# A change to a kernel

A Trainium2 kernel in Tile. Each change is traced through the code before it is run; then its result is given, and at the end why.

## The inputs

From the reference program:

~~~python
D_MODEL = 1024
BATCH = 1
SEQ = 512
DEPTH = 1
GRID_W = 64
N_Q_HEADS = 16
N_KV_HEADS = 4
HEAD_DIM = 64
ROPE_THETA = 10000.0
Q_BLOCK = 128
SSD_EXPAND = 2
D_INNER = SSD_EXPAND * D_MODEL
SSD_HEAD_DIM = 64
N_SSD_HEADS = D_INNER // SSD_HEAD_DIM
N_SSD_GROUPS = 4
D_STATE = 128
D_CONV = 5
CHUNK = 128
D_FF = 4 * D_MODEL
EPS = 1e-6
ATTN_Q_DIM = N_Q_HEADS * HEAD_DIM
ATTN_KV_DIM = N_KV_HEADS * HEAD_DIM
CONV_DIM = D_INNER + 2 * N_SSD_GROUPS * D_STATE
D_IN_PROJ = ATTN_Q_DIM + 2 * ATTN_KV_DIM + CONV_DIM + D_INNER + 2 * N_SSD_HEADS + 2 * D_MODEL
DEPTH_2 = 2
N_A = max(1, DEPTH_2 // 2)
N_B = DEPTH_2 - N_A
D_RNN = 1280
RNN_BLOCKS = 10
RNN_BW = D_RNN // RNN_BLOCKS
CONV_WIDTH = 4
LRU_C = 8.0
N_HEADS = 8
QK_NOPE = 128
QK_ROPE = 64
V_DIM = 128
KV_RANK = 256
Q_RANK = 384
ATTN_SCALE = (QK_NOPE + QK_ROPE) ** -0.5
_drawn_inputs = setup_inputs
def setup_inputs(seed=0):
    out = dict(first_inputs(seed))
    for name, value in second_inputs(seed + 1).items():
        if name != "x":
            out[name + "_2"] = value
    return out
def setup_inputs(seed=0):
    import zlib
    import numpy as np
    out = dict(_drawn_inputs(seed))
    spreads = {}
    factors = {'norm1_w': 8.0,
     'norm2_w': 5.822,
     'q_norm_w': 8.0,
     'k_norm_w': 8.0,
     'conv_b': 8.0,
     'ssd_D': 8.0,
     'ssd_norm_w': 8.0,
     'norm_a_2': 4.027,
     'b_rg_2': 8.0,
     'b_ig_2': 8.0,
     'norm_kv_2': 8.0,
     'kv_norm_2': 8.0,
     'norm_b_2': 8.0,
     'q_norm_2': 8.0,
     'final_norm_2': 2.839}
    for name, (base, spread) in spreads.items():
        noise = np.random.default_rng([zlib.crc32(name.encode()), seed]).standard_normal(out[name].shape)
        drawn = base * np.exp(spread * noise) if base else spread * noise
        out[name] = __import__('jax').numpy.asarray(drawn.astype(out[name].dtype))
    for name, factor in factors.items():
        out[name] = (out[name] * factor).astype(out[name].dtype)
    return out
~~~

## The kernel

This version passes the check below. Parts that the changes do not touch are left out, as marked.

~~~python
from contextlib import ExitStack, contextmanager
import concourse.bass as bass
import concourse.tile as tile
from concourse import mybir
F32 = mybir.dt.float32
F32R = mybir.dt.float32r
AF = mybir.ActivationFunctionType
ALU = mybir.AluOpType
AX = mybir.AxisListType
PSUM = bass.MemoryType.PSUM
T = 512
NT = 4
# ... lines 13 to 27 stand in the diff
        self.stack = []
        self.lo_n = 0
    @contextmanager
    def phase(self, nt=0, nbig=0, side="left"):
        i = self.nm("p")
        with ExitStack() as st:
            def pool(n, bufs):
                return st.enter_context(self.tc.tile_pool(name=n + i, bufs=bufs, side=side, reuse_waits="tile"))
            p = {"sm": pool("sm", 2), "c": pool("c", 1)}
            if nt:
                p["t"] = pool("t", nt)
            if nbig:
                p["big"] = pool("big", nbig)
            self.stack.append(p)
            yield
            self.stack.remove(p)
    def pool(self, k):
        return next(p[k] for p in reversed(self.stack) if k in p)
    def nm(self, s):
        self.n += 1
        return f"{s}{self.n}"
    def c(self, shape, name, dt=F32):
        return self.pool("c").tile(shape, dt, name=name, tag=name)
    def t(self, name="t", dt=F32, shape=(128, 512)):
        return self.pool("t").tile(list(shape), dt, tag="t", name=self.nm(name))
    def big(self, name, dt=F32):
        return self.pool("big").tile([128, 8, 512], dt, tag="big", name=self.nm(name))
    def ps(self, shape=(128, 512), name="px"):
        return self.px.tile(list(shape), F32, tag="px", name=self.nm(name))
    def pm(self, shape=(128, 512), name="pm"):
        return self.mm.tile(list(shape), F32, tag="mm", name=self.nm(name))
    def small(self, shape, tag, dt=F32, bufs=2):
        return self.pool("sm").tile(list(shape), dt, tag=tag, name=self.nm(tag), bufs=bufs)
    def dump(self, name, ap):
        if name in self.dbg:
            self.nc.sync.dma_start(out=self.dbg[name], in_=ap)
    def weight(self, ap):
        nc = self.nc
        n = 1
        for s in ap.shape[1:]:
            n *= s
        raw = self.wr.tile([128, 1024], F32, tag="wr", name=self.nm("wr"))
        hi = self.wh.tile([128, 1024], F32R, tag="wh", name=self.nm("wh"))
        lo = self.wl.tile([128, 1024], F32R, tag="wl", name=self.nm("wl"))
        v = [x[:, :n].rearrange("p (k m) -> p k m", k=ap.shape[1]) for x in (raw, hi, lo)]
        nc.sync.dma_start(out=v[0], in_=ap)
        nc.scalar.copy(out=hi[:, :n], in_=raw[:, :n])
        self.lo_n += 1
        eng = nc.gpsimd if self.lo_n % 3 == 0 else nc.vector
        eng.tensor_tensor(out=lo[:, :n], in0=raw[:, :n], in1=r32(hi[:, :n]), op=ALU.subtract)
        return v[1], v[2]
    def split(self, hi, lo, src, eng=None):
        self.nc.scalar.copy(out=hi, in_=src)
        (eng or self.nc.vector).tensor_tensor(out=lo, in0=src, in1=r32(hi), op=ALU.subtract)
    def mm3(self, out, lh, ll, rh, rl, start, stop):
        m = self.nc.tensor.matmul
# ... lines 84 to 106 stand in the diff
    def gemm_tm(self, blocks, lhs, evac, n):
        for b, blk in enumerate(blocks):
            pss = [self.pm() for _ in range(NT)]
            tot = sum(ap.shape[1] for ap in blk)
            k0 = 0
            for ap in blk:
                wh, wl = self.weight(ap)
                for t in range(NT):
                    for kk in range(ap.shape[1]):
                        lh, ll = lhs(k0 + kk)
                        s = slice(t * 128, t * 128 + 128)
                        self.mm3(pss[t][:, :n], lh[:, s], ll[:, s], wh[:, kk], wl[:, kk],
                                 k0 + kk == 0, k0 + kk == tot - 1)
                k0 += ap.shape[1]
# ... lines 121 to 137 stand in the diff
        x = self.c(shape, name + "_s")
        (eng or self.nc.sync).dma_start(out=x, in_=self.a[name] if src is None else src)
        return x
    def mod_tiles(self, js):
        nc = self.nc
        for j in js:
            w = self.wr.tile([128, 1024], F32, tag="wr", name=self.nm("wada"))
            nc.sync.dma_start(out=w, in_=self.a["w_ada"][j])
            nc.vector.scalar_tensor_tensor(out=w, in0=w, scalar=1.0, in1=self.cs, op0=ALU.mult,
                                           op1=ALU.mult, accum_out=self.modc[:, j:j + 1])
    def transpose_norm(self, xt, rs, outs):
        nc = self.nc
        for t in range(NT):
# ... lines 151 to 153 left out
            for kg in range(2):
                p = self.ps((128, 4, 128), "pt")
                for k in range(4):
                    kk = kg * 4 + k
# ... lines 158 to 167 left out
    def token_stats(self, x, t, dst, d=1024):
        nc = self.nc
        j = self.small([128, 1024], "xn")
        ss = self.small([128, 1], "ss", bufs=4)
        nc.scalar.activation(out=j, in_=x, func=AF.Square, accum_out=ss)
        self.rstd(ss, d, None, out=dst)
# ... lines 174 to 179 left out
        nc.vector.reciprocal(out=z, in_=z)
# ... lines 181 to 189 left out
        self.modc = self.c([128, 48], "modc")
        self.bada = self.load("b_ada", [128, 48])
        self.n1 = self.load("norm1_w", [128, 8])
        self.n2 = self.load("norm2_w", [128, 8])
    def block1_start(self):
# ... lines 195 to 198 left out
        th = self.small([128, 1024], "xn")
        nc.scalar.activation(out=th, in_=cb, func=AF.Tanh, scale=0.5)
        nc.vector.scalar_tensor_tensor(out=self.cs, in0=th, scalar=1.0, in1=cb, op0=ALU.add, op1=ALU.mult)
        nc.vector.tensor_scalar(out=self.cs, in0=self.cs, scalar1=0.5, scalar2=None, op0=ALU.mult)
    def mod_cols(self, j0, n):
        s = slice(j0, j0 + n)
# ... lines 205 to 226 stand in the diff
        nc, a = self.nc, self.a
        self.convw = self.load("conv_w", [128, 24, 5])
        self.convb = self.load("conv_b", [128, 24])
        for x in (self.convw, self.convb):
# ... lines 231 to 234 left out
        acol = self.load("A_log", [128, 1])
        nc.scalar.activation(out=acol, in_=acol, func=AF.Exp)
# ... lines 237 to 243 stand in the diff
        nc.vector.tensor_copy(out=self.sel, in_=sel0)
        self.csb = self.c([128, 512], "csb", F32R)
        self.tk1 = self.c([128, 4, 128], "tk1")
        self.tk2 = self.c([128, 4, 128], "tk2")
        self.dcy = self.c([128, 2, 64], "dcy")
        def evac(m, ps):
            x = self.t("dtx")
            nc.scalar.activation(out=x, in_=ps, func=AF.Identity, bias=dtb)
            dt = self.t("dt")
            self.softplus(dt, x, [self.t("sp"), self.t("sp"), self.t("sp")])
            av = self.t("av")
            nc.vector.tensor_scalar(out=av, in0=dt, scalar1=acol, scalar2=None, op0=ALU.mult)
# ... lines 256 to 262 stand in the diff
                nc.vector.tensor_copy(out=cs[p:p + 32], in_=inc[p:p + 32])
                nc.vector.memset(cs[p + 32:p + 64, :, 0:1], 0.0)
                nc.vector.tensor_copy(out=cs[p + 32:p + 64, :, 1:128], in_=inc[p + 32:p + 64, :, 0:127])
# ... lines 266 to 282 left out
            for src, dst in ((dv, self.tk1), (t2, self.tk2)):
                p = self.ps((128, 4, 128))
                for c in range(4):
                    nc.tensor.transpose(out=p[:, c], in_=src[:, c], identity=self.ident)
                nc.scalar.copy(out=dst, in_=p)
            p = self.ps((128, 2, 64))
            for c in (1, 2):
# ... lines 290 to 321 stand in the diff
                nc.tensor.transpose(out=p[:, c], in_=xsT[i][:, c * 128:c * 128 + 128], identity=self.ident)
            nc.scalar.copy(out=xtm[:, :, i * 128:i * 128 + 128], in_=p)
        Btm = self.t("Btm", shape=(128, 4, 128))
        p = self.ps((128, 4, 128))
# ... lines 326 to 331 stand in the diff
            nc.tensor.matmul(p[:, c], lhsT=BT[:, s], rhs=CT[:, s], start=True, stop=True)
        cb = []
        for i in range(2):
# ... lines 335 to 361 stand in the diff
                eo = hb(self.tk2[:, cc, 64 + o:64 + o + 8])
                if cc in seen:
                    y = self.t("yo")
                    nc.vector.tensor_tensor(out=v8(y), in0=v8(p), in1=eo, op=ALU.mult)
                    nc.gpsimd.tensor_tensor(out=yoff[:, cc], in0=yoff[:, cc], in1=y, op=ALU.add)
# ... lines 367 to 379 stand in the diff
                h = g * 8 + j * 2 + hh
                pf = self.ps((128, 4, 128), "pf")
                pg = self.ps((128, 4, 128), "pg")
                for p, s in ((pf, h), (pg, 32 + h)):
                    nc.tensor.matmul(p.rearrange("p c l -> p (c l)"), lhsT=self.sel[:, s:s + 1].to_broadcast([128, 128]),
# ... lines 385 to 387 left out
                for c in range(4):
                    k = self.tk1[:, c]
                    nc.scalar.activation(out=e[:, c], in_=pg[:, c], func=AF.Identity, scale=-1.0,
                                         bias=k[:, 32 + h:33 + h])
                    nc.vector.scalar_tensor_tensor(out=e[:, c], in0=pf[:, c], scalar=k[:, h:h + 1], in1=e[:, c],
                                                   op0=ALU.subtract, op1=ALU.min)
                    nc.scalar.activation(out=w[:, c], in_=cb[1][:, c], func=AF.Identity, scale=k[:, 96 + h:97 + h])
                    nc.vector.scalar_tensor_tensor(out=w[:, c], in0=cb[0][:, c], scalar=k[:, 64 + h:65 + h],
                                                   in1=w[:, c], op0=ALU.mult, op1=ALU.add)
# ... lines 397 to 402 stand in the diff
                nc.tensor.matmul(y[:, s], lhsT=yoff[:, c, j * 128:j * 128 + 128], rhs=self.ident, start=True,
                                 stop=False, skip_group_check=True)
                for hh in range(2):
                    nc.tensor.matmul(y[64 * hh:64 * hh + 64, s], lhsT=xtm[:, c, (j * 2 + hh) * 64:(j * 2 + hh) * 64 + 64],
                                     rhs=Ms[hh][:, c], start=False, stop=True, skip_group_check=True)
            i = g * 4 + j
# ... lines 409 to 460 stand in the diff
        nc.vector.tensor_reduce(out=nmax, in_=p, axis=AX.X, op=ALU.max, negate=True)
        e = self.t("pr")
        s = self.small([128, 1], "psum", bufs=4)
        nc.scalar.activation(out=e[:, :n], in_=p, func=AF.Exp, bias=nmax, accum_out=s)
        nc.vector.reciprocal(out=s, in_=s)
        if half:
            nc.vector.tensor_scalar(out=e[:, :n], in0=e[:, :n], scalar1=s, scalar2=0.5, op0=ALU.mult, op1=ALU.mult)
# ... lines 468 to 478 stand in the diff
            A = self.c([128, 4, 64], nme + "A")
            B = self.c([128, 4, 64], nme + "B")
            for o, src, i in ((A, cos, 0), (B, sin, 1)):
# ... lines 482 to 570 stand in the diff
                self.split(mh[:, m], ml[:, m], th)
            self.gemm_cm([[a["w_attn_out"][m]]], lambda k: (oh[:, k], ol[:, k]), evac)
# ... lines 573 to 586 left out
    def residual_setup(self):
        nc, a = self.nc, self.a
        xb = self.big("x")
        xv = xb.rearrange("p a b -> p (a b)").rearrange("p (t d) -> p t d", t=NT)
        for t in range(NT):
            nc.sync.dma_start(out=xv[:, t], in_=a["x"][t])
        self.xv = xv
# ... lines 594 to 604 left out
    def mlp(self):
        nc, a, xv = self.nc, self.a, self.xv
        rs = self.c([128, NT], "rs2")
# ... lines 608 to 612 left out
        hh, hl = self.big("h2", F32R), self.big("h2", F32R)
        self.transpose_norm(lambda t: xv[:, t], lambda t: rs[:, t:t + 1], [(g2, self.modc[:, 24:32], hh, hl)])
        for ch in range(4):
            rt = []
            def evac(m, ps):
                r = self.t("r")
                nc.scalar.activation(out=r, in_=ps, func=AF.Relu)
                nc.gpsimd.tensor_tensor(out=r, in0=r, in1=r, op=ALU.mult)
                hi, lo = self.t("rh", F32R), self.t("rl", F32R)
                self.split(hi, lo, r)
                rt.append((hi, lo))
            self.gemm_cm([[a["w_mlp1"][ch * 8 + m]] for m in range(8)], lambda k: (hh[:, k], hl[:, k]), evac,
                         halves=4 if ch == 0 else 0)
# ... lines 626 to 628 left out
    def rglru(self):
        nc, a = self.nc, self.a
        xv = self.xv
        rs = self.c([128, NT], "rsa")
# ... lines 633 to 635 left out
        hh, hl = self.big("ha", F32R), self.big("ha", F32R)
# ... lines 637 to 650 left out
        nc.vector.tensor_scalar(out=spn, in0=sp, scalar1=-4.0, scalar2=None, op0=ALU.mult)
        rhs = lambda k: (hh[:, k], hl[:, k])
# ... lines 653 to 658 stand in the diff
                def evac(m, ps):
                    pad = self.pool("sm").tile([128, 516], F32, tag="pad", name=self.nm("pad"))
                    nc.gpsimd.memset(pad[:, 0:3], 0.0)
                    nc.scalar.copy(out=pad[:, 3:515], in_=ps)
                    nc.vector.tensor_scalar(out=xb, in0=pad[:, 0:512], scalar1=cw[:, i, 0:1], scalar2=col(cb),
                                            op0=ALU.mult, op1=ALU.add)
                    for j in range(1, 4):
                        nc.vector.scalar_tensor_tensor(out=xb, in0=pad[:, j:j + 512], scalar=cw[:, i, j:j + 1],
                                                       in1=xb, op0=ALU.mult, op1=ALU.add)
# ... lines 668 to 670 left out
                pr, pi = self.ps(), self.ps()
                nc.tensor.matmul(pr, lhsT=wg[:, 0], rhs=xb, start=True, stop=True)
                nc.tensor.matmul(pi, lhsT=wg[:, 1], rhs=xb, start=True, stop=True)
                th, ti, ty = self.t("thr"), self.t("thi"), self.t("ty")
                nc.scalar.activation(out=th, in_=pr, func=AF.Tanh, scale=0.5, bias=col(br))
                nc.scalar.activation(out=ti, in_=pi, func=AF.Tanh, scale=0.5, bias=col(bi))
                nc.scalar.activation(out=ty, in_=th, func=AF.Tanh, scale=col(spp), bias=col(spp))
# ... lines 678 to 686 stand in the diff
                    nc.scalar.activation(out=s, in_=ps, func=AF.Tanh, scale=0.5)
# ... lines 688 to 695 stand in the diff
                nc.vector.tensor_tensor(out=vv[j], in0=vv[j], in1=sg[j], op=ALU.mult)
                hi, lo = self.t("yh", F32R), self.t("yl", F32R)
                self.split(hi, lo, vv[j])
                yT.append((hi, lo))
# ... lines 700 to 704 left out
    def rope(self, dst_hi, dst_lo, src, cos, sin, nh):
# ... lines 706 to 708 left out
        m1 = self.t("rp", shape=(128, nh, 64))
        m2 = self.t("rp", shape=(128, nh, 64))
# ... lines 711 to 718 left out
    def mla_in(self):
        nc, a = self.nc, self.a
        xv = self.xv
        keep = self.stack[-2]["t"]
        def kt(name):
            return keep.tile([128, 512], F32R, tag="t", name=self.nm(name))
        rs = self.c([128, NT], "rsb")
# ... lines 726 to 733 left out
        kh, kl = self.big("hk", F32R), self.big("hk", F32R)
# ... lines 735 to 768 left out
        self.kr = []
# ... lines 770 to 786 left out
    def mla(self):
        nc, a, xv, ckT, cqT, kr = self.nc, self.a, self.xv, self.ckT, self.cqT, self.kr
# ... lines 789 to 796 left out
        for half in range(2):
# ... lines 798 to 817 left out
            for hh in range(4):
# ... lines 819 to 839 left out
                for kt in range(4):
# ... lines 841 to 845 left out
                    ph, pl = self.t("ph", F32R), self.t("pl", F32R)
# ... lines 847 to 864 left out
def emit(tc, a, out, dbg=None, stages=("b1", "b2")):
    with ExitStack() as ctx:
        b = Build(tc, ctx, a, out, dbg)
        tail = ctx.enter_context(ExitStack())
        with b.phase():
            b.setup()
            if "b1" in stages:
                b.mod_setup()
                with ExitStack() as A:
                    A.enter_context(b.phase(nbig=3))
                    b.block1_start()
# ... lines 876 to 893 stand in the diff
                    b.mh, b.ml = b.big("mh", F32R), b.big("ml", F32R)
                    b.merge()
# ... lines 896 to 900 left out
            else:
                tail.enter_context(b.phase(nbig=1, side="right"))
                xb = b.big("x")
# ... lines 904 to 953 left out
    ws = i["w_ssd_out"][0].reshape(4, 4, 128, 4, 2, 128)
# ... lines 955 to 988 left out
    th = f(10000.0)
# ... lines 990 to 1014 left out
~~~

## The check

Each version is built for the chip and then run in the instruction-level simulator with its race detector on. The run must end, and the outputs must be finite and agree with the reference within bounds. A version can fail by a data race, a semaphore race, a deadlock, NaN or inf, wrong values, a read of memory that it has not written, or a refusal by the build. The simulator fills memory that was never written with NaN and refuses most reads of bytes that still belong to an earlier tile. Tile gives a tile its slot at its first write; tiles of one tag take their slots in the order in which the code first writes them, while other ready work may be reordered; a deadlock over slots is found when the kernel is built.

## Change 1, to the kernel above

~~~diff
--- before.py
+++ after.py
@@ -13,15 +13,18 @@
 EPS = 1e-6
 SCALE_B = (128 + 64) ** -0.5
 NEG = -1.0e30
+WB = 3
+NSSD = 34
+NATT = 17
 def r32(ap):
     return ap.bitcast(F32)
 class Build:
     def __init__(self, tc, ctx, a, out, dbg=None):
         self.tc, self.nc, self.a, self.out, self.dbg = tc, tc.nc, a, out, dbg or {}
         enter = ctx.enter_context
-        self.wr = enter(tc.tile_pool(name="wr", bufs=4))
-        self.wh = enter(tc.tile_pool(name="wh", bufs=4))
-        self.wl = enter(tc.tile_pool(name="wl", bufs=4))
+        self.wr = enter(tc.tile_pool(name="wr", bufs=WB))
+        self.wh = enter(tc.tile_pool(name="wh", bufs=WB))
+        self.wl = enter(tc.tile_pool(name="wl", bufs=WB))
         self.mm = enter(tc.tile_pool(name="mm", bufs=4, space=PSUM))
         self.px = enter(tc.tile_pool(name="px", bufs=4, space=PSUM))
         self.n = 0
@@ -84,23 +87,28 @@
         m(out, lhsT=lh, rhs=rh, start=start, stop=False)
         m(out, lhsT=lh, rhs=rl, start=False, stop=False)
         m(out, lhsT=ll, rhs=rh, start=False, stop=stop)
-    def gemm_cm(self, blocks, rhs, evac, halves=0):
+    def gemm_cm(self, blocks, rhs, evac, halves=0, kouter=0):
         m = 0
         while m < len(blocks):
-            n = min(halves, len(blocks) - m) if m == 0 and halves else 1
+            n = min(halves or kouter, len(blocks)) if m == 0 and (halves or kouter) else 1
             pss = [self.pm() for _ in range(n)]
-            ws = [[self.weight(ap) for ap in blocks[m + i]] for i in range(n)]
-            cuts = [(0, 256), (256, 512)] if n > 1 else [(0, 512)]
+            ws = []
+            for i in range(n):
+                w = []
+                for ap in blocks[m + i]:
+                    wh, wl = self.weight(ap)
+                    w += [(wh[:, kk], wl[:, kk]) for kk in range(ap.shape[1])]
+                ws.append(w)
+            kt = len(ws[0])
+            cuts = [(0, 256), (256, 512)] if n > 1 and halves else [(0, 512)]
+            ks = [[k] for k in range(kt)] if n > 1 and kouter else [range(kt)]
             for c0, c1 in cuts:
-                for i in range(n):
-                    k = 0
-                    tot = sum(ap.shape[1] for ap in blocks[m + i])
-                    for (wh, wl), ap in zip(ws[i], blocks[m + i]):
-                        for kk in range(ap.shape[1]):
+                for kr in ks:
+                    for i in range(n):
+                        for k in kr:
                             rh, rl = rhs(k)
-                            self.mm3(pss[i][:, c0:c1], wh[:, kk], wl[:, kk], rh[:, c0:c1], rl[:, c0:c1],
-                                     k == 0, k == tot - 1)
-                            k += 1
+                            self.mm3(pss[i][:, c0:c1], ws[i][k][0], ws[i][k][1], rh[:, c0:c1], rl[:, c0:c1],
+                                     k == 0, k == kt - 1)
             for i in range(n):
                 evac(m + i, pss[i])
             m += n
@@ -121,17 +129,19 @@
                 if k0 == tot:
                     for t in range(NT):
                         evac(b, t, pss[t][:, :n])
-    def rstd(self, ss, d, tag, out=None, bias=None):
-        nc = self.nc
-        shape = list(ss.shape)
-        r = self.small(shape, tag) if out is None else out
-        nc.scalar.activation(out=r, in_=ss, func=AF.Sqrt, scale=1.0 / d, bias=self.eps)
-        nc.vector.reciprocal(out=r, in_=r)
+    def rstd(self, ss, d, tag, out=None):
+        g = self.nc.gpsimd
+        r = self.small(list(ss.shape), tag) if out is None else out
+        g.tensor_scalar(out=r, in0=ss, scalar1=1.0 / d, scalar2=EPS, op0=ALU.mult, op1=ALU.add)
+        g.tensor_tensor(out=r, in0=r, in1=self.mhalf.to_broadcast(list(ss.shape)) if len(ss.shape) == 2 else
+                        self.mhalf.unsqueeze(2).to_broadcast(list(ss.shape)), op=ALU.pow)
         return r
     def setup(self):
         nc, a = self.nc, self.a
         self.eps = self.c([128, 1], "eps")
         nc.vector.memset(self.eps, EPS)
+        self.mhalf = self.c([128, 1], "mhalf")
+        nc.vector.memset(self.mhalf, -0.5)
         self.ident = self.c([128, 128], "ident")
         nc.sync.dma_start(out=self.ident, in_=a["k_ident"])
     def load(self, name, shape, src=None, eng=None):
@@ -205,22 +215,31 @@
         self.nc.vector.tensor_tensor(out=self.modc[:, s], in0=self.modc[:, s], in1=self.bada[:, s], op=ALU.add)
     def norm1(self):
         nc, a = self.nc, self.a
+        rs = self.c([128, NT], "rs1")
         xb = self.big("x")
         xv = xb.rearrange("p a b -> p (a b)").rearrange("p (t d) -> p t d", t=NT)
-        rs = self.c([128, NT], "rs1")
         for t in range(NT):
             nc.sync.dma_start(out=xv[:, t], in_=a["x"][t])
+        for t in range(NT):
             self.token_stats(xv[:, t], t, rs[:, t:t + 1])
-        js = []
+            nc.vector.tensor_scalar(out=xv[:, t], in0=xv[:, t], scalar1=rs[:, t:t + 1], scalar2=None, op0=ALU.mult)
+        self.g1 = self.c([128, 8], "g1")
         for k in range(8):
-            js += [8 + k, k]
-        self.mod_tiles(js)
-        self.mod_cols(0, 16)
-        self.g1 = self.c([128, 8], "g1")
-        nc.vector.scalar_tensor_tensor(out=self.g1, in0=self.modc[:, 8:16], scalar=1.0, in1=self.n1,
-                                       op0=ALU.add, op1=ALU.mult)
-        self.transpose_norm(lambda t: xv[:, t], lambda t: rs[:, t:t + 1],
-                            [(self.g1, self.modc[:, 0:8], self.hh, self.hl)])
+            p = self.ps()
+            for t in range(NT):
+                nc.tensor.transpose(out=p[:, t * 128:t * 128 + 128], in_=xv[:, t, k * 128:k * 128 + 128],
+                                    identity=self.ident)
+            xt = self.t("xt")
+            nc.scalar.copy(out=xt, in_=p)
+            self.mod_tiles([8 + k, k])
+            j = slice(k, k + 9, 8)
+            nc.vector.tensor_tensor(out=self.modc[:, j], in0=self.modc[:, j], in1=self.bada[:, j], op=ALU.add)
+            g = self.g1[:, k:k + 1]
+            nc.vector.scalar_tensor_tensor(out=g, in0=self.modc[:, 8 + k:9 + k], scalar=1.0, in1=self.n1[:, k:k + 1],
+                                           op0=ALU.add, op1=ALU.mult)
+            nc.vector.tensor_scalar(out=xt, in0=xt, scalar1=g, scalar2=self.modc[:, k:k + 1], op0=ALU.mult,
+                                    op1=ALU.add)
+            self.split(self.hh[:, k], self.hl[:, k], xt, eng=nc.gpsimd)
     def h(self, k):
         return self.hh[:, k], self.hl[:, k]
     def ssd_setup(self):
@@ -237,7 +256,7 @@
         nc.vector.tensor_scalar(out=acol, in0=acol, scalar1=-1.0, scalar2=None, op0=ALU.mult)
         sgn = self.load("k_sgn", [128, 1])
         self.tri = self.load("k_tri", [128, 2, 128])
-        self.ones = self.c([128, 512], "ones")
+        self.ones = self.c([128, 128], "ones")
         nc.vector.memset(self.ones, 1.0)
         sel0 = self.load("k_sel", [128, 64])
         self.sel = self.c([128, 64], "sel", F32R)
@@ -256,7 +275,7 @@
             inc = self.t("inc", shape=(128, 4, 128))
             for c in range(4):
                 s = slice(c * 128, c * 128 + 128)
-                nc.vector.tensor_tensor_scan(out=inc[:, c], data0=self.ones[:, s], data1=av[:, s], initial=0.0,
+                nc.vector.tensor_tensor_scan(out=inc[:, c], data0=self.ones, data1=av[:, s], initial=0.0,
                                              op0=ALU.mult, op1=ALU.add)
             cs = self.t("csx", shape=(128, 4, 128))
             for p in (0, 64):
@@ -290,32 +309,53 @@
                 nc.tensor.matmul(p[:, c - 1], lhsT=e4[:, c:c + 1].to_broadcast([128, 128]),
                                  rhs=self.ident[:, 0:64], start=True, stop=True)
             nc.scalar.copy(out=self.dcy, in_=p)
-        self.gemm_cm([[a["w_dt"][0]]], self.h, evac)
-        self.dump("tk1", self.tk1)
-        self.dump("tk2", self.tk2)
-    def ssd_group(self, g):
-        nc, a = self.nc, self.a
-        tiles = [g * 4 + i for i in range(4)] + [16 + g, 20 + g]
-        res = []
-        def conv(m, ps):
-            m = tiles[m]
-            pad = self.pool("sm").tile([128, 516], F32, tag="pad", name=self.nm("pad"))
-            nc.gpsimd.memset(pad[:, 0:2], 0.0)
-            nc.gpsimd.memset(pad[:, 514:516], 0.0)
-            nc.scalar.copy(out=pad[:, 2:514], in_=ps)
-            acc = self.t("acc")
-            nc.vector.tensor_scalar(out=acc, in0=pad[:, 0:512], scalar1=self.convw[:, m, 0:1],
-                                    scalar2=self.convb[:, m:m + 1], op0=ALU.mult, op1=ALU.add)
-            for j in range(1, 5):
-                nc.vector.scalar_tensor_tensor(out=acc, in0=pad[:, j:j + 512], scalar=self.convw[:, m, j:j + 1],
-                                               in1=acc, op0=ALU.mult, op1=ALU.add)
-            th = self.t("th")
-            nc.scalar.activation(out=th, in_=acc, func=AF.Tanh)
-            nc.vector.scalar_tensor_tensor(out=th, in0=th, scalar=1.0, in1=acc, op0=ALU.add, op1=ALU.mult)
-            res.append(th)
-        self.gemm_cm([[a["w_xbc"][m]] for m in tiles], self.h, conv)
-        xsT, BT, CT = res[:4], res[4], res[5]
-        xtm = self.pool("sm").tile([128, 4, 512], F32, tag="m8", name=self.nm("xtm"), bufs=3)
+        self.dt_product = lambda: self.gemm_cm([[a["w_dt"][0]]], self.h, evac)
+    def conv(self, m, ps):
+        nc = self.nc
+        pad = self.pool("sm").tile([128, 516], F32, tag="pad", name=self.nm("pad"))
+        nc.gpsimd.memset(pad[:, 0:2], 0.0)
+        nc.gpsimd.memset(pad[:, 514:516], 0.0)
+        nc.scalar.copy(out=pad[:, 2:514], in_=ps)
+        acc = self.t("acc")
+        nc.vector.tensor_scalar(out=acc, in0=pad[:, 0:512], scalar1=self.convw[:, m, 0:1],
+                                scalar2=self.convb[:, m:m + 1], op0=ALU.mult, op1=ALU.add)
+        for j in range(1, 5):
+            nc.vector.scalar_tensor_tensor(out=acc, in0=pad[:, j:j + 512], scalar=self.convw[:, m, j:j + 1],
+                                           in1=acc, op0=ALU.mult, op1=ALU.add)
+        th = self.t("th")
+        nc.scalar.activation(out=th, in_=acc, func=AF.Tanh)
+        nc.vector.scalar_tensor_tensor(out=th, in0=th, scalar=1.0, in1=acc, op0=ALU.add, op1=ALU.mult)
+        return th
+    def xbc(self, g, i, kouter=0):
+        tiles = [g * 4 + k for k in range(4)] + [16 + g, 20 + g]
+        i = i if isinstance(i, list) else [i]
+        self.gemm_cm([[self.a["w_xbc"][tiles[k]]] for k in i], self.h,
+                     lambda m, ps: self.xb[g].append(self.conv(tiles[i[m]], ps)), kouter=kouter)
+    def z(self, g, j):
+        nc = self.nc
+        def evac(m, ps):
+            th = self.t("zt")
+            nc.scalar.activation(out=th, in_=ps, func=AF.Tanh, scale=0.5)
+            nc.vector.scalar_tensor_tensor(out=th, in0=th, scalar=1.0, in1=ps, op0=ALU.add, op1=ALU.mult)
+            self.zt[g, j] = th
+        self.gemm_cm([[self.a["w_z"][g * 4 + j]]], self.h, evac)
+    def ssd_out(self, g, mp):
+        nc = self.nc
+        wh, wl = self.weight(self.a["w_ssd_out"][g * 4 + mp])
+        for mi in range(2):
+            ps = self.pm()
+            for k in range(4):
+                hi, lo = self.ssdT[g][k]
+                self.mm3(ps, wh[:, mi * 4 + k], wl[:, mi * 4 + k], hi, lo, k == 0, k == 3)
+            dst = self.accS[:, mp * 2 + mi]
+            if g == 0:
+                nc.scalar.copy(out=dst, in_=ps)
+            else:
+                nc.vector.tensor_tensor(out=dst, in0=dst, in1=ps, op=ALU.add)
+    def ssd_core(self, g):
+        nc = self.nc
+        xsT, BT, CT = self.xb[g][:4], self.xb[g][4], self.xb[g][5]
+        xtm = self.pool("sm").tile([128, 4, 512], F32, tag="xtm", name=self.nm("xtm"), bufs=1)
         for i in range(4):
             p = self.ps((128, 4, 128))
             for c in range(4):
@@ -326,6 +366,7 @@
         for c in range(4):
             nc.tensor.transpose(out=p[:, c], in_=BT[:, c * 128:c * 128 + 128], identity=self.ident)
         nc.scalar.copy(out=Btm, in_=p)
+        yield
         p = self.ps((128, 4, 128))
         for c in range(4):
             s = slice(c * 128, c * 128 + 128)
@@ -335,27 +376,29 @@
             x = self.t("cb", shape=(128, 4, 128))
             nc.vector.tensor_tensor(out=x, in0=p, in1=self.tri[:, i:i + 1].to_broadcast([128, 4, 128]), op=ALU.mult)
             cb.append(x)
-        yoff = self.pool("sm").tile([128, 4, 512], F32, tag="m8", name=self.nm("yoff"), bufs=3)
+        yoff = self.pool("sm").tile([128, 4, 512], F32, tag="yoff", name=self.nm("yoff"), bufs=1)
         def hb(ap):
             return ap.unsqueeze(2).to_broadcast([128, 8, 64])
         def v8(ap):
             return ap.rearrange("p (h d) -> p h d", h=8)
         seen = set()
-        for d, order in ((0, (0, 1, 2)), (1, (3, 2, 1))):
-            prev = None
-            for c in order:
+        prev = {}
+        for step in range(3):
+            for d in range(2):
+                c = step if d == 0 else 3 - step
                 xw = self.t("xw")
                 o = 32 * d + g * 8
                 nc.vector.tensor_tensor(out=v8(xw), in0=v8(xtm[:, c]), in1=hb(self.tk2[:, c, o:o + 8]), op=ALU.mult)
                 p = self.ps()
                 nc.tensor.matmul(p, lhsT=Btm[:, c], rhs=xw, start=True, stop=True)
                 st = self.t("st")
-                if prev is None:
+                if step == 0:
                     nc.scalar.copy(out=st, in_=p)
                 else:
-                    nc.vector.tensor_tensor(out=v8(st), in0=v8(prev), in1=hb(self.dcy[:, c - 1, o:o + 8]), op=ALU.mult)
+                    nc.gpsimd.tensor_tensor(out=v8(st), in0=v8(prev[d]), in1=hb(self.dcy[:, c - 1, o:o + 8]),
+                                            op=ALU.mult)
                     nc.vector.tensor_tensor(out=st, in0=st, in1=p, op=ALU.add)
-                prev = st
+                prev[d] = st
                 cc = c + 1 if d == 0 else c - 1
                 p = self.ps()
                 nc.tensor.matmul(p, lhsT=CT[:, cc * 128:cc * 128 + 128], rhs=st, start=True, stop=True)
@@ -367,13 +410,8 @@
                 else:
                     nc.vector.tensor_tensor(out=v8(yoff[:, cc]), in0=v8(p), in1=eo, op=ALU.mult)
                     seen.add(cc)
-        zt = {}
-        def zevac(m, ps):
-            th = self.t("zt")
-            nc.scalar.activation(out=th, in_=ps, func=AF.Tanh, scale=0.5)
-            nc.vector.scalar_tensor_tensor(out=th, in0=th, scalar=1.0, in1=ps, op0=ALU.add, op1=ALU.mult)
-            zt[m] = th
-        ssdT = []
+                yield
+        out = self.ssdT[g] = []
         for j in range(4):
             Ms = []
             for hh in range(2):
@@ -397,6 +435,7 @@
                 nc.scalar.activation(out=e, in_=e, func=AF.Exp)
                 nc.gpsimd.tensor_tensor(out=e, in0=e, in1=w, op=ALU.mult)
                 Ms.append(e)
+            yield
             y = self.ps()
             for c in range(4):
                 s = slice(c * 128, c * 128 + 128)
@@ -409,52 +448,67 @@
             yd = self.t("yd")
             nc.vector.scalar_tensor_tensor(out=yd, in0=xsT[j], scalar=self.ssdD[:, i:i + 1], in1=y, op0=ALU.mult,
                                            op1=ALU.add)
-            self.gemm_cm([[a["w_z"][i]]], self.h, lambda m, ps: zevac(j, ps))
-            nc.vector.scalar_tensor_tensor(out=yd, in0=yd, scalar=0.5, in1=zt[j], op0=ALU.mult, op1=ALU.mult)
-            sq = self.t("sq")
+            nc.vector.scalar_tensor_tensor(out=yd, in0=yd, scalar=0.5, in1=self.zt.pop((g, j)), op0=ALU.mult,
+                                           op1=ALU.mult)
             if i == 0:
                 nc.scalar.activation(out=self.ssacc, in_=yd, func=AF.Square)
             else:
+                sq = self.t("sq")
                 nc.scalar.activation(out=sq, in_=yd, func=AF.Square)
                 nc.gpsimd.tensor_tensor(out=self.ssacc, in0=self.ssacc, in1=sq, op=ALU.add)
             hi, lo = self.t("yh", F32R), self.t("yl", F32R)
             nw = self.ssdn[:, i:i + 1]
             nc.scalar.activation(out=hi, in_=yd, func=AF.Identity, scale=nw)
             nc.vector.scalar_tensor_tensor(out=lo, in0=yd, scalar=nw, in1=r32(hi), op0=ALU.mult, op1=ALU.subtract)
-            ssdT.append((hi, lo))
-            if "yssd" in self.dbg:
-                nc.sync.dma_start(out=self.dbg["yssd"][:, i], in_=yd)
-        for mp in range(4):
-            wh, wl = self.weight(a["w_ssd_out"][g * 4 + mp])
-            for mi in range(2):
-                ps = self.pm()
-                for k in range(4):
-                    self.mm3(ps, wh[:, mi * 4 + k], wl[:, mi * 4 + k], ssdT[k][0], ssdT[k][1], k == 0, k == 3)
-                dst = self.accS[:, mp * 2 + mi]
-                if g == 0:
-                    nc.scalar.copy(out=dst, in_=ps)
-                else:
-                    nc.vector.tensor_tensor(out=dst, in0=dst, in1=ps, op=ALU.add)
+            out.append((hi, lo))
+            yield
     def ssd(self):
         nc, a = self.nc, self.a
         self.ssacc = self.c([128, 512], "ssacc")
+        self.xb = [[] for _ in range(4)]
+        self.zt, self.ssdT = {}, {}
+        self.xbc(0, [0, 1, 2, 3], kouter=4)
+        self.dt_product()
+        self.xbc(0, [4, 5])
+        gts = []
         for g in range(4):
-            self.ssd_group(g)
-            self.mod_tiles(list(range(16 + 8 * g, 24 + 8 * g)))
-        self.mod_cols(16, 32)
+            fill = []
+            so = [lambda mp=mp: self.ssd_out(g - 1, mp) for mp in range(4)] if g else []
+            zs = [lambda j=j: self.z(g, j) for j in range(4)]
+            if g < 3:
+                xs = [lambda i=i: self.xbc(g + 1, i) for i in range(6)]
+            else:
+                xs = [lambda m=m: self.gate_tile(8 + m, gts) for m in range(6)]
+            fill = so + [xs[0], zs[0], xs[1], zs[1], xs[2], zs[2], xs[3], zs[3], xs[4], xs[5]]
+            core = list(range(15))
+            n = 0
+            for step, _ in enumerate(self.ssd_core(g)):
+                while n < len(fill) and n * 13 <= (step + 1) * len(fill):
+                    fill[n]()
+                    n += 1
+            while n < len(fill):
+                fill[n]()
+                n += 1
+        for m in range(6, 8):
+            self.gate_tile(8 + m, gts)
+        for mp in range(4):
+            self.ssd_out(3, mp)
         R = self.t("R")
         p = self.ps()
-        nc.tensor.matmul(p, lhsT=self.ones[:, 0:128], rhs=self.ssacc, start=True, stop=True)
+        nc.tensor.matmul(p, lhsT=self.ones, rhs=self.ssacc, start=True, stop=True)
         nc.scalar.activation(out=R, in_=p, func=AF.Sqrt, scale=1.0 / 2048, bias=self.eps)
         nc.vector.reciprocal(out=R, in_=R)
         acc = self.accS
-        def evac(m, ps):
-            th = self.t("gt")
-            nc.scalar.activation(out=th, in_=ps, func=AF.Tanh, scale=0.5)
-            nc.vector.scalar_tensor_tensor(out=acc[:, m], in0=th, scalar=1.0, in1=acc[:, m], op0=ALU.add, op1=ALU.mult)
+        for m in range(8):
             nc.gpsimd.tensor_tensor(out=acc[:, m], in0=acc[:, m], in1=R, op=ALU.mult)
-        self.gemm_cm([[a["w_gate"][8 + m]] for m in range(8)], self.h, evac)
+            nc.vector.scalar_tensor_tensor(out=acc[:, m], in0=gts[m], scalar=1.0, in1=acc[:, m], op0=ALU.add,
+                                           op1=ALU.mult)
         self.dump("accS", acc)
+    def gate_tile(self, m, out, t=None):
+        th = (t or self.t)("gt")
+        self.gemm_cm([[self.a["w_gate"][m]]], self.h,
+                     lambda i, ps: self.nc.scalar.activation(out=th, in_=ps, func=AF.Tanh, scale=0.5))
+        out.append(th)
     def softmax_tile(self, p, n, half=False):
         nc = self.nc
         nmax = self.small([128, 1], "nmax", bufs=4)
@@ -468,11 +522,11 @@
         else:
             nc.vector.tensor_scalar(out=e[:, :n], in0=e[:, :n], scalar1=s, scalar2=None, op0=ALU.mult)
         return e
-    def attention(self):
+    def attn_tables(self):
         nc, a = self.nc, self.a
         cos = self.load("k_cos1", [128, 4, 64])
         sin = self.load("k_sin1", [128, 4, 64])
-        tab = {}
+        self.tab = {}
         for nme in ("q", "k"):
             w = self.c([128, 2, 64], nme + "nw")
             nc.sync.dma_start(out=w, in_=a[nme + "_norm_w"].unsqueeze(0).to_broadcast([128, 2, 64]))
@@ -482,89 +536,118 @@
                 nc.vector.tensor_tensor(out=o, in0=src, in1=w[:, i:i + 1].to_broadcast([128, 4, 64]), op=ALU.mult)
                 if nme == "q":
                     nc.vector.tensor_scalar(out=o, in0=o, scalar1=0.125, scalar2=None, op0=ALU.mult)
-            tab[nme] = (A, B)
-        oh, ol = self.oh, self.ol
-        for g in range(4):
-            qkv = self.pool("sm").tile([128, 4, 384], F32, tag="qkv", name=self.nm("qkv"), bufs=2)
-            self.gemm_tm([[a["w_qkv"][g, i] for i in range(4)]], self.h,
-                         lambda b, t, ps: nc.scalar.copy(out=qkv[:, t], in_=ps), 384)
-            ss = self.small([128, 4, 5], "ss5")
+            self.tab[nme] = (A, B)
+    def qkv(self, g):
+        nc, a = self.nc, self.a
+        qkv = self.pool("sm").tile([128, 4, 384], F32, tag="qkv", name=self.nm("qkv"), bufs=2)
+        self.gemm_tm([[a["w_qkv"][g, i] for i in range(4)]], self.h,
+                     lambda b, t, ps: nc.scalar.copy(out=qkv[:, t], in_=ps), 384)
+        yield
+        ss = self.small([128, 4, 5], "ss5")
+        for t in range(NT):
+            sq = self.small([128, 320], "sq")
+            nc.scalar.activation(out=sq, in_=qkv[:, t, 0:320], func=AF.Square)
+            nc.vector.tensor_reduce(out=ss[:, t], in_=sq.rearrange("p (h d) -> p h d", h=5), axis=AX.X, op=ALU.add)
+        rs = self.rstd(ss, 64, "rs5")
+        vv = self.t("v", F32R, (128, 4, 128))
+        self.split(vv[:, :, 0:64], vv[:, :, 64:128], qkv[:, :, 320:384])
+        for t in range(NT):
+            xq = qkv[:, t, 0:320].rearrange("p (h d) -> p h d", h=5)
+            nc.vector.tensor_tensor(out=xq, in0=xq, in1=rs[:, t].unsqueeze(2).to_broadcast([128, 5, 64]),
+                                    op=ALU.mult)
+        yield
+        def stack(st):
+            p = self.ps()
             for t in range(NT):
-                sq = self.small([128, 320], "sq")
-                nc.scalar.activation(out=sq, in_=qkv[:, t, 0:320], func=AF.Square)
-                nc.vector.tensor_reduce(out=ss[:, t], in_=sq.rearrange("p (h d) -> p h d", h=5), axis=AX.X, op=ALU.add)
-            rs = self.rstd(ss, 64, "rs5")
-            vv = self.t("v", F32R, (128, 4, 128))
-            self.split(vv[:, :, 0:64], vv[:, :, 64:128], qkv[:, :, 320:384])
-            stk, kst = [], []
+                nc.tensor.transpose(out=p[:, t * 128:t * 128 + 128], in_=r32(st[:, t]), identity=self.ident)
+            q = self.t("stk", F32R)
+            nc.scalar.copy(out=q, in_=p)
+            return q
+        stk, kst = [], []
+        for h in (4, 0, 1, 2, 3):
+            A, B = self.tab["k" if h == 4 else "q"]
+            m1 = self.small([128, 4, 64], "m1", bufs=3)
+            m2 = self.small([128, 4, 64], "m2", bufs=3)
+            x = qkv[:, :, h * 64:h * 64 + 64]
+            x5 = x.rearrange("p t (f r e) -> p t f r e", f=2, r=2)
+            B5 = B.rearrange("p t (f r e) -> p t f r e", f=2, r=2)
+            o5 = m2.rearrange("p t (f r e) -> p t f r e", f=2, r=2)
+            nc.vector.tensor_tensor(out=m1, in0=x, in1=A, op=ALU.mult)
+            for r in range(2):
+                nc.vector.tensor_tensor(out=o5[:, :, :, r], in0=x5[:, :, :, 1 - r], in1=B5[:, :, :, r], op=ALU.mult)
+            nc.vector.tensor_tensor(out=m1, in0=m1, in1=m2, op=ALU.add)
+            st = self.t("st", F32R, (128, 4, 128))
+            if h < 4:
+                self.split(st[:, :, 0:64], st[:, :, 64:128], m1)
+                stk.append(stack(st))
+            else:
+                sl = self.t("st", F32R, (128, 4, 128))
+                self.split(st[:, :, 0:64], sl[:, :, 0:64], m1)
+                for x in (st, sl):
+                    nc.scalar.copy(out=x[:, :, 64:128], in_=r32(x[:, :, 0:64]))
+                    kst.append(stack(x))
+            yield
+        self.qk[g] = (stk, kst, vv)
+    def heads(self, g):
+        nc = self.nc
+        stk, (kh, kl), vv = self.qk.pop(g)
+        def scores(h):
+            pr = []
             for t in range(NT):
-                xq = qkv[:, t, 0:320].rearrange("p (h d) -> p h d", h=5)
-                nc.vector.tensor_tensor(out=xq, in0=xq, in1=rs[:, t].unsqueeze(2).to_broadcast([128, 5, 64]),
-                                        op=ALU.mult)
-            def stack(st):
+                p = self.ps()
+                s = slice(t * 128, t * 128 + 128)
+                nc.tensor.matmul(p, lhsT=stk[h][:, s], rhs=kh, start=True, stop=False)
+                nc.tensor.matmul(p, lhsT=stk[h][:, s], rhs=kl, start=False, stop=True)
+                pr.append(self.softmax_tile(p, 512))
+            return pr
+        nxt = scores(0)
+        yield
+        for h in range(4):
+            pr = nxt
+            if h < 3:
+                nxt = scores(h + 1)
+                yield
+            po = self.ps()
+            for kt in range(4):
                 p = self.ps()
                 for t in range(NT):
-                    nc.tensor.transpose(out=p[:, t * 128:t * 128 + 128], in_=r32(st[:, t]), identity=self.ident)
-                q = self.t("stk", F32R)
-                nc.scalar.copy(out=q, in_=p)
-                return q
-            for h in (4, 0, 1, 2, 3):
-                A, B = tab["k" if h == 4 else "q"]
-                m1 = self.small([128, 4, 64], "m1", bufs=3)
-                m2 = self.small([128, 4, 64], "m2", bufs=3)
-                x = qkv[:, :, h * 64:h * 64 + 64]
-                x5 = x.rearrange("p t (f r e) -> p t f r e", f=2, r=2)
-                B5 = B.rearrange("p t (f r e) -> p t f r e", f=2, r=2)
-                o5 = m2.rearrange("p t (f r e) -> p t f r e", f=2, r=2)
-                nc.vector.tensor_tensor(out=m1, in0=x, in1=A, op=ALU.mult)
-                for r in range(2):
-                    nc.vector.tensor_tensor(out=o5[:, :, :, r], in0=x5[:, :, :, 1 - r], in1=B5[:, :, :, r], op=ALU.mult)
-                nc.vector.tensor_tensor(out=m1, in0=m1, in1=m2, op=ALU.add)
-                st = self.t("st", F32R, (128, 4, 128))
-                if h < 4:
-                    self.split(st[:, :, 0:64], st[:, :, 64:128], m1)
-                    stk.append(stack(st))
-                else:
-                    sl = self.t("st", F32R, (128, 4, 128))
-                    self.split(st[:, :, 0:64], sl[:, :, 0:64], m1)
-                    for x in (st, sl):
-                        nc.scalar.copy(out=x[:, :, 64:128], in_=r32(x[:, :, 0:64]))
-                        kst.append(stack(x))
-            kh, kl = kst
-            for h in range(4):
-                pr = []
-                for t in range(NT):
-                    p = self.ps()
-                    s = slice(t * 128, t * 128 + 128)
-                    nc.tensor.matmul(p, lhsT=stk[h][:, s], rhs=kh, start=True, stop=False)
-                    nc.tensor.matmul(p, lhsT=stk[h][:, s], rhs=kl, start=False, stop=True)
-                    pr.append(self.softmax_tile(p, 512))
-                po = self.ps()
-                for kt in range(4):
-                    p = self.ps()
-                    for t in range(NT):
-                        nc.tensor.transpose(out=p[:, t * 128:t * 128 + 128], in_=pr[t][:, kt * 128:kt * 128 + 128],
-                                            identity=self.ident)
-                    ph, pl = self.t("ph", F32R), self.t("pl", F32R)
-                    self.split(ph, pl, p)
-                    nc.tensor.matmul(po, lhsT=vv[:, kt], rhs=ph, start=kt == 0, stop=False)
-                    nc.tensor.matmul(po, lhsT=vv[:, kt], rhs=pl, start=False, stop=kt == 3)
-                if h % 2 == 0:
-                    of = self.t("of")
-                d = slice(64 * (h % 2), 64 * (h % 2) + 64)
-                e = slice(64 * (1 - h % 2), 64 * (1 - h % 2) + 64)
-                nc.scalar.copy(out=of[d], in_=po[e])
-                nc.vector.tensor_tensor(out=of[d], in0=of[d], in1=po[d], op=ALU.add)
-                if h % 2 == 1:
-                    m = g * 2 + h // 2
-                    self.split(oh[:, m], ol[:, m], of)
+                    nc.tensor.transpose(out=p[:, t * 128:t * 128 + 128], in_=pr[t][:, kt * 128:kt * 128 + 128],
+                                        identity=self.ident)
+                ph, pl = self.t("ph", F32R), self.t("pl", F32R)
+                self.split(ph, pl, p)
+                nc.tensor.matmul(po, lhsT=vv[:, kt], rhs=ph, start=kt == 0, stop=False)
+                nc.tensor.matmul(po, lhsT=vv[:, kt], rhs=pl, start=False, stop=kt == 3)
+            if h % 2 == 0:
+                of = self.t("of")
+            d = slice(64 * (h % 2), 64 * (h % 2) + 64)
+            e = slice(64 * (1 - h % 2), 64 * (1 - h % 2) + 64)
+            nc.scalar.copy(out=of[d], in_=po[e])
+            nc.vector.tensor_tensor(out=of[d], in0=of[d], in1=po[d], op=ALU.add)
+            if h % 2 == 1:
+                m = g * 2 + h // 2
+                self.split(self.oh[:, m], self.ol[:, m], of)
+            yield
+    def attention(self, gt):
+        self.attn_tables()
+        self.qk = {}
+        self.gts = []
+        for _ in self.qkv(0):
+            pass
+        for g in range(4):
+            nxt = self.qkv(g + 1) if g < 3 else iter(())
+            k = 0
+            for _ in self.heads(g):
+                next(nxt, None)
+                if k % 4 == 1:
+                    self.gate_tile(len(self.gts), self.gts, gt)
+                k += 1
+            for _ in nxt:
+                pass
     def merge(self):
         nc, a = self.nc, self.a
         oh, ol, acc, mh, ml = self.oh, self.ol, self.accS, self.mh, self.ml
         for m in range(8):
-            th = self.t("gt")
-            self.gemm_cm([[a["w_gate"][m]]], self.h,
-                         lambda i, ps: nc.scalar.activation(out=th, in_=ps, func=AF.Tanh, scale=0.5))
+            th = self.gts[m]
             def evac(i, ps):
                 nc.vector.scalar_tensor_tensor(out=th, in0=th, scalar=1.0, in1=ps, op0=ALU.add, op1=ALU.mult)
                 nc.vector.tensor_tensor(out=th, in0=th, in1=acc[:, m], op=ALU.add)
@@ -653,6 +736,7 @@
         yT = []
         for i0 in range(0, 10, 5):
             av, vv, ib, sg = [], [], [], []
+            v5 = self.pool("sm").tile([128, 5, 512], F32, tag="v5", name=self.nm("v5"), bufs=1)
             for i in range(i0, i0 + 5):
                 col = lambda x: x[:, i:i + 1]
                 xb = self.t("xb")
@@ -678,9 +762,9 @@
                 nc.scalar.activation(out=th, in_=th, func=AF.Exp, scale=col(spn), bias=col(spn))
                 nc.vector.scalar_tensor_tensor(out=ti, in0=ti, scalar=1.0, in1=xb, op0=ALU.add, op1=ALU.mult)
                 nc.gpsimd.tensor_tensor(out=xb, in0=th, in1=th, op=ALU.mult)
-                nc.vector.scalar_tensor_tensor(out=ty, in0=xb, scalar=1.0, in1=ty, op0=ALU.add, op1=ALU.mult)
+                nc.vector.scalar_tensor_tensor(out=v5[:, i - i0], in0=xb, scalar=1.0, in1=ty, op0=ALU.add, op1=ALU.mult)
                 av.append(th)
-                vv.append(ty)
+                vv.append(v5[:, i - i0])
                 ib.append(ti)
                 s = self.t("sg")
                 def gevac(m, ps):
@@ -688,8 +772,7 @@
                     nc.vector.scalar_tensor_tensor(out=s, in0=s, scalar=1.0, in1=ps, op0=ALU.add, op1=ALU.mult)
                 self.gemm_cm([[a["w_in_a"][10 + i]]], rhs, gevac)
                 sg.append(s)
-            for j in range(5):
-                nc.scalar.activation(out=vv[j], in_=vv[j], func=AF.Sqrt, scale=1.0 / 16.0)
+            nc.scalar.activation(out=v5, in_=v5, func=AF.Sqrt, scale=1.0 / 16.0)
             for j in range(5):
                 nc.vector.tensor_tensor(out=vv[j], in0=vv[j], in1=ib[j], op=ALU.mult)
                 nc.vector.tensor_tensor_scan(out=vv[j], data0=av[j], data1=vv[j], initial=0.0, op0=ALU.mult, op1=ALU.add)
@@ -876,18 +959,21 @@
                     b.hh, b.hl, b.accS = b.big("hh", F32R), b.big("hl", F32R), b.big("accS")
                     with b.phase(nt=8, nbig=1):
                         b.norm1()
-                    with b.phase(nt=28):
+                    with b.phase(nt=NSSD):
                         b.ssd_setup()
                         b.ssd()
                     O = A.enter_context(ExitStack())
-                    O.enter_context(b.phase(nbig=2))
+                    O.enter_context(b.phase(nbig=2, nt=8))
                     b.oh, b.ol = b.big("oh", F32R), b.big("ol", F32R)
-                    with b.phase(nt=19):
-                        b.attention()
+                    gt = lambda n, p=b.pool("t"): p.tile([128, 512], F32, tag="t", name=b.nm(n))
+                    with b.phase(nt=NATT):
+                        b.attention(gt)
                     tail.enter_context(b.phase(nbig=1, side="right"))
                     b.residual_setup()
                     G = ExitStack()
-                    G.enter_context(b.phase(nt=5, side="right"))
+                    G.enter_context(b.phase(nt=3, side="right"))
+                    b.mod_tiles(list(range(16, 48)))
+                    b.mod_cols(16, 32)
                     b.gate_rows()
                     M = ExitStack()
                     M.enter_context(b.phase(nbig=2, side="right"))
~~~

### Trace

1. The diff, hunk by hunk.
- Constants `WB = 3`, `NSSD = 34`, `NATT = 17`; pools `wr`, `wh`, `wl` go from 4 to 3 slots.
- `gemm_cm`: a flat weight list per block, optional `kouter`; PSUM tag `mm`.
- `rstd`: moved to GpSimd with `pow` and a new `mhalf`.
- `norm1`: scales `xv` in place, transposes per k, and calls `mod_tiles` per k.
- `ones` shrinks to [128,128].
- SSD: split into `conv`, `xbc`, `z`, `ssd_out` and the generator `ssd_core`; tag `m8` becomes `xtm` and `yoff`, one slot each.
- `ssd`: fills products between yields and collects `gts`.
- Attention: `qkv` and `heads` become generators, interleaved; gates go to a `t` pool of 8 in the O phase.
- `merge` reads `self.gts`.
- `rglru`: one `v5` tile and one Sqrt.
- `emit`: new slot counts, and `mod_tiles(16..47)` moved after attention.

2. Weights. Does `xbc(0, [0,1,2,3], kouter=4)` stall with 3 slots? Four `wh` tiles are written, and the fourth needs `wh[0]` released. In code, `wh[0]` is last read at k=7, i=0, after k=0, i=3, which needs `wh[3]`. The matmuls of i=0, k=1..7 write `pss[0]` alone and depend on nothing from i=3, so they are ready work that may move ahead. They release `wh[0]`. The `halves=4` product has the same shape: the second cut of i=0 is independent of i=3. This closes as long as ready matmuls are reordered, which the stated rule allows. The four `pss` tiles fit the 4 `mm` slots, one bank each, so each `start=True` clears only its own bank's bits.

3. `rstd`. `mhalf` is memset in `setup` before any use. Its [128,1] view broadcasts to [128,1], or through `unsqueeze(2)` to [128,4,5]. In the printed calls `ss` is an SBUF small tile, so GpSimd may read it. Whether GpSimd accepts `pow` the Trainium skill does not say.

4. `norm1`. `slice(k, k+9, 8)` names columns k and k+8, which are exactly the two written by `mod_tiles([8+k, k])`. `xt` is one tile per k in 8 slots. `split` with GpSimd reads `xt` and `hi` in SBUF. Closed.

5. SSD order. `ssd_core` yields once after Btm (s=0), six times in the state loop (s=1..6), then at s=7+2j and s=8+2j. After step s, floor((s+1)L/13)+1 fills have run, at most L.
- g=0, L=10: s=7 gives 7 items, including z0, z1, z2. s=9 gives 8, including z3.
- g≥1, L=14: s=7 gives 9 items (4 outputs, xs0, z0, xs1, z1, xs2). s=11 gives 13, including z2 and z3.

`self.zt.pop((g, j))` for j=2 comes after s=11, so every z exists. The late-bound `g` in the lambdas is used within its own trip. `xb[g+1]` has six entries before the next core.

6. SSD slots. At the start of core 2, `xb` holds 6 and `ssdT` of the earlier group 8. Btm, two `cb` and state temporaries bring about 21. The four `ssd_out` calls are done after s=2. Near j=2 about 17 are live, and at the end 8 gates, 8 hi/lo and R make 17. All fit in 34. `xtm` and `yoff` of one group are last read before the next group's code. Closed.

7. Space. SSD phase: +6 tiles (+12 KiB), weights -12 KiB, sm -8 KiB, ones -1.5 KiB, so it shrinks. Attention: +16 KiB for gates, -4 KiB for two tiles, -12 KiB for weights, net 0 beside the tiny `mhalf`. `rglru`: +10 KiB -12 KiB. The total base cannot be formed.

8. Attention counts. `heads` yields 8 times: Y0 after scores(0), Y1 after scores(1), Y2 after PV0, Y3 after scores(2), Y4 after PV1, then Y5, Y6, Y7. Each runs one `next(nxt)`. `k % 4 == 1` gives two gates per group, eight in all, in the other pool. The calls into `qkv(g+1)` do: Y0 the product, Y1 `vv'`, Y2 head 4 (two `kst'`), Y3 head 0 (`stk'[0]`).

9. Do 17 slots of tag `t` suffice? Trace g=0.
- Start: `stk` 4, `kh`, `kl`, `vv` = 7.
- scores(0), scores(1): 8 `pr` tiles; `stk[0]` and `stk[1]` are done. Live 2+2+1+8 = 13.
- Y1: `vv'`, 14. PV0: `ph`, `pl` reach 16; they go, and `of` comes. `pr0` is released. Live 2+2+1+4+1+1 = 11.
- Y2: `st`, `sl` are temporary and two `kst'` stay: 13.
- scores(2): four `pr`, and `stk[2]` is released before the fourth: 16.
- Y3: `st` takes the 17th; its transposes into PSUM release it before `nc.scalar.copy(out=q, in_=p)` first writes `stk'[0]`. Live 17.

The list now: `stk[3]` 1, `kh`/`kl` 2, `vv` 1, `pr1` 4, `pr2` 4, `of` 1, `vv'` 1, `kst'` 2, `stk'[0]` 1 = 17.

10. Next in code is PV1: `self.split(ph, pl, p)` first writes `ph`, an 18th tile, and `pl`, a 19th. Can any of the 17 be released without `ph`?
- `of` is read by `self.split(self.oh[:, m], self.ol[:, m], of)` after PV1's `po`.
- `stk[3]`, `kh`, `kl` wait for scores(3), whose score tiles come later in the px order.
- `vv` is read by PV1's own matmuls. `pr2` waits for PV2. `vv'`, `kst'` and `stk'[0]` wait for group 1.
- `pr1` needs the transposes of kt=1,2,3, each into a new px tile. In tag px the first writes run p(kt=0), `po`, p(kt=1). The first write of `po` is the matmul with `rhs=ph`. So p(kt=1) cannot precede `ph`, and `pr1` stays.

Could the scheduler postpone `stk'[0]` and take `ph` first? Both have tag `t`, and first writes of one tag keep code order, so `stk'[0]` comes first. The cycle is closed: `ph` waits for a slot, and every slot waits for work behind `ph`. Unlike step 2, no ready instruction frees one.

11. The rest. PV2: `vv`, `pr2` 4, `pr3` 4, `vv'`, `kst'` 2, `stk'` 3 = 15, plus `ph` and `pl` = 17, which fits. `merge` reads eight `gts` held in the O pool. `v5` slices are all written before the single Sqrt. The moved `mod_tiles` precedes `gate_rows`; the definition of `cs` is left out.

12. Weighing. The slot cycle in the first group's second head is certain under the slot rules and is found at build time. GpSimd `pow` and the unseen space total are only possible refusals. The forecast is a deadlock over slots of tag `t` in attention, where 19 are needed and `NATT` gives 17.

Verdict before the run: it deadlocks (chance of passing: 7 in 100).

### Result

The version deadlocked.

~~~text
DeadlockException: Deadlock detected!
Tile ph957_5105 (needed by I-5107, InstTensorCopy from kernel.py::83) is waiting for a slot of tag 't' of pool 'tp798' (bufs=17); all of that tag's slots are held by of925_5014, pr886_4878, pr890_4888, pr894_4898, pr898_4908, pr936_5048, pr940_5058, pr944_5068, pr948_5078, stk828_4630, stk830_4638, stk850_4702, stk931_5033, stk933_5041, stk954_5097, v822_4607, v906_4929.
Tile m11106_5679 (needed by I-5681, InstTensorTensor from kernel.py::575) is waiting for a slot of tag 'm1' of pool 'smp798' (bufs=3); all of that tag's slots are held by m11013_5301, m1968_5148, m1989_5204.
Tile m21170_5867 (needed by I-5869, InstTensorTensor from kernel.py::577) is waiting for a slot of tag 'm2' of pool 'smp798' (bufs=3); all of that tag's slots are held by m21107_5680, m21131_5746, m21149_5811.
Tile wh1575_7377 (needed by I-7380, InstTensorCopy from kernel.py::77) is waiting for a slot of tag 'wh' of pool 'wh' (bufs=3); all of that tag's slots are held by wh1563_7272, wh1567_7307, wh1571_7342.
Tile wr1586_7481 (needed by I-7484, InstDMACopy from kernel.py::76) is waiting for a slot of tag 'wr' of pool 'wr' (bufs=3); all of that tag's slots are held by wr1574_7376, wr1578_7411, wr1582_7446.
If the tiles on a line above must be live at the same time, raise bufs= for their tag or give some of them another tag.
  line 1097, in kernel: with tile.TileContext(nc) as tc:
~~~

## Trying a fix

Step 10 found it: `ph957` waits behind 17 holders in `tp798`, among them `of925`, `v906` and the next group's `stk931`, `stk933`, `stk954`. Delaying those three past the second head's product supplies the missing slots without space. The `m1`, `m2`, `wh` and `wr` lines follow from the stall.

~~~diff
--- before.py
+++ after.py
@@ -638,5 +638,6 @@
             k = 0
             for _ in self.heads(g):
-                next(nxt, None)
+                if k not in (2, 3):
+                    next(nxt, None)
                 if k % 4 == 1:
                     self.gate_tile(len(self.gts), self.gts, gt)
~~~

Skipping the two calls leaves 14 tiles before the second head's product, so `ph` and `pl` reach 16 of 17. Head 4 then runs at 9, scores(3) reaches 14, and PV2 starts at 13 and reaches 15. The drain loop finishes the heads left over. Space and arithmetic do not change. Still open are GpSimd `pow`, the phase with 3 tiles around the left-out `gate_rows`, and the `halves=4` product with 3 weight slots, which the deadlock may have hidden. Chance of passing: 71 in 100.

The patched version passed the check.

The run confirms that skipping k = 2 and 3 removes the slot deadlock with `NATT = 17`; the patched version was not run on a chip. The patch cures the fault for the check: fewer tiles are live at once. `pow`, the phase with three tiles and the `halves=4` product, doubted in the forecast, passed too. Given up is some interleaving: no `qkv` work is issued at those two yields, and head 3 falls to the drain loop.

## Why change 1 failed

The deciding rule is Tile's: the first writes of one tag keep code order. An earlier first write therefore takes the last slot even when a later one is what would free the others. Before the change the code first wrote no tile of the next group in this tag until after the current group's last value product, and the tag had 19 slots.

On a chip. The build stops while the instructions are being ordered, so no program exists and nothing reaches a chip.

The trace in hindsight. Steps 9 and 10 decided it, and their counts hold.

Step 3 left GpSimd `pow` open and step 7 left the space total open, since the base is not printed. The patched version keeps `pow` and every pool size of the change, so the check accepts both. Step 2 rested on reordering of ready matmuls; the patched version still has `WB = 3`. Step 11 left the definition of `cs` unseen, and the moved `mod_tiles` passes.

To carry over. When a generator of the next group's work is interleaved with the current group's in one tag, recount the live tiles at each yield, and check whether the next first write can get a slot without work that depends on that write.
